# A change to a kernel

A Trainium2 kernel in raw Bass. Each change is traced through the code before it is run; then its result is given, and at the end why.

## The inputs

From the reference program:

~~~python
D_MODEL = 1024
BATCH = 1
SEQ = 1024
DEPTH = 2
CHUNK = 64
HEAD_DIM = 64
A_Q_HEADS = 8
A_KV_HEADS = 2
A_WINDOW = 128
A_WINDOW_CHUNKS = A_WINDOW // CHUNK
B_HEADS = 8
SB_BLOCK = 128
C_HEADS = 16
C_LEFT_CHUNKS = 8
C_REL_CLIP = 256
C_REL_SIZE = (CHUNK - 1) + C_REL_CLIP + 1
T5_BUCKETS = 32
T5_MAX_DIST = 128
N_GROUPS = 4
EXPERTS_PER_GROUP = 8
N_EXPERTS = N_GROUPS * EXPERTS_PER_GROUP
D_EXPERT = 512
MOE_TOP_K = 2
MOE_BLOCK = 128
DEEPNORM_ALPHA = (2 * DEPTH) ** 0.25
DEEPNORM_BETA = (8 * DEPTH) ** -0.25
LN_EPS = 1e-5
NEG_INF = -1e30
N_EVEN = (DEPTH + 1) // 2
N_ODD = DEPTH // 2
A_Q_W = A_Q_HEADS * HEAD_DIM
A_KV_W = A_KV_HEADS * HEAD_DIM
B_W = B_HEADS * HEAD_DIM
AB_SPLIT_SIZES = (A_Q_W, A_KV_W, A_KV_W, B_W, B_W, B_W)
AB_IN = sum(AB_SPLIT_SIZES)
AB_OUT = A_Q_W + B_W
C_W = C_HEADS * HEAD_DIM
kernel_name = "hybrid_swa_stickbreak_chunkattn_hmoe"
_drawn_inputs = setup_inputs
def setup_inputs(seed: int = 0) -> dict:
    key = jax.random.key(seed)
    ks = jax.random.split(key, 18)
    f32 = jnp.float32
    nrm = lambda k, shape, sc: jax.random.normal(k, shape, f32) * sc
    return {
        "x": nrm(ks[0], (BATCH, SEQ, D_MODEL), 1.0),
        "ab_w_in": nrm(ks[1], (N_EVEN, D_MODEL, AB_IN), D_MODEL ** -0.5),
        "ab_w_out": nrm(ks[2], (N_EVEN, AB_OUT, D_MODEL), AB_OUT ** -0.5 * DEEPNORM_BETA),
        "ab_sinks": nrm(ks[3], (N_EVEN, A_Q_HEADS), 0.5),
        "t5_bias": nrm(ks[4], (T5_BUCKETS, A_Q_HEADS), 0.5),
        "c_w_in": nrm(ks[5], (N_ODD, D_MODEL, 3 * C_W), D_MODEL ** -0.5),
        "c_w_out": nrm(ks[6], (N_ODD, C_W, D_MODEL), C_W ** -0.5 * DEEPNORM_BETA),
        "c_rel_bias": nrm(ks[7], (N_ODD, C_HEADS, C_REL_SIZE), 0.5),
        "ln_gain": 1.0 + nrm(ks[8], (DEPTH, 2, D_MODEL), 0.02),
        "ln_bias": nrm(ks[9], (DEPTH, 2, D_MODEL), 0.02),
        "moe_w_group": nrm(ks[10], (DEPTH, D_MODEL, N_GROUPS), D_MODEL ** -0.5),
        "moe_b_group": nrm(ks[11], (DEPTH, N_GROUPS), 0.01),
        "moe_w_router": nrm(ks[12], (DEPTH, N_GROUPS, D_MODEL, EXPERTS_PER_GROUP), D_MODEL ** -0.5),
        "moe_b_router": nrm(ks[13], (DEPTH, N_GROUPS, EXPERTS_PER_GROUP), 0.01),
        "moe_w_gate": nrm(ks[14], (DEPTH, N_EXPERTS, D_MODEL, D_EXPERT), D_MODEL ** -0.5),
        "moe_w_up": nrm(ks[15], (DEPTH, N_EXPERTS, D_MODEL, D_EXPERT), D_MODEL ** -0.5),
        "moe_w_down": nrm(ks[16], (DEPTH, N_EXPERTS, D_EXPERT, D_MODEL), D_EXPERT ** -0.5 * DEEPNORM_BETA),
    }
def setup_inputs(seed=0):
    import zlib
    import numpy as np
    out = dict(_drawn_inputs(seed))
    spreads = {}
    factors = {'ab_sinks': 25.416,
     'c_rel_bias': 2.957,
     'moe_b_group': 17.033,
     'moe_b_router': 7.258,
     't5_bias': 2.956}
    for name, (base, spread) in spreads.items():
        noise = np.random.default_rng([zlib.crc32(name.encode()), seed]).standard_normal(out[name].shape)
        drawn = base * np.exp(spread * noise) if base else spread * noise
        out[name] = jnp.asarray(drawn.astype(out[name].dtype))
    for name, factor in factors.items():
        out[name] = (out[name] * factor).astype(out[name].dtype)
    return out
~~~

## The kernel

This version passes the check below. Parts that the changes do not touch are left out, as marked.

~~~python
import math
from contextlib import ExitStack
import numpy as np
import concourse.bass as bass
import concourse.mybir as mybir
F32 = mybir.dt.float32
F32R = mybir.dt.float32r
BF16 = mybir.dt.bfloat16
I32 = mybir.dt.int32
ALU = mybir.AluOpType
ACT = mybir.ActivationFunctionType
AX = mybir.AxisListType
P = 128
SEQ = 1024
D = 1024
TILES = SEQ // P
CH = D // P
DH = 64
BANK = 512
CHUNK = 64
ALPHA = 4 ** 0.25
LN_EPS = 1e-5
NEG = -1e30
GROUPS, PER_GROUP = 4, 8
EXPERTS = GROUPS * PER_GROUP
FF = 512
FCH = FF // P
PAIRS = 2 * SEQ
EXTRA = PAIRS // P - 1
BLOCKS = EXPERTS + EXTRA
NO_ROW = 4 * PAIRS
LINE_A, LINE_C = 384, 768
SLOT_W = 4096
KB = 256
AT_X_HI, AT_X_LO, AT_ROWS, AT_WORK = 0, 32, 64, 96
# ... lines 36 to 69 left out
        self.index = {(j.m, j.pair.n): i for i, j in enumerate(self.jobs)}
# ... lines 71 to 132 left out
    def __init__(self, eng, sem, base=0):
        self.eng, self.sem, self.base, self.n = eng, sem, base, 0
    def link(self, ins):
        self.n += 1
        ins.then_inc(self.sem, 1)
        self.eng.wait_ge(self.sem, self.base + self.n)
def build(nc, x, ab_w_in, ab_w_out, ab_sinks, t5_bias, c_w_in, c_w_out, c_rel_bias, ln_gain, ln_bias,
          moe_w_group, moe_b_group, moe_w_router, moe_b_router, moe_w_gate, moe_w_up, moe_w_down, out):
    ctx = ExitStack()
    with ctx:
# ... lines 143 to 147 left out
        lines_a_dram = nc.dram_tensor("bias_lines_a", [8, LINE_A], F32)
# ... lines 149 to 152 left out
        ident = sb("ident", [P, P])
        psum = ctx.enter_context(nc.psum_tensor("psum", [P, 8 * BANK], F32))
        def bank(b, n=1):
            return psum[:, b * BANK:(b + n) * BANK]
# ... lines 157 to 159 left out
        w_pair = sb("w_pair", [P, 2, TILES])
        slot_rows = sb("slot_rows", [P, BLOCKS, 2], I32)
        plan = sb("plan", [P, EXTRA + 2], I32)
        stats = sb("stats", [P, 4, 20])
# ... lines 164 to 172 left out
        def place(kb, elements, dt=F32):
            names[0] += 1
            assert kb * 1024 + elements * (2 if dt == BF16 else 4) <= ARENA_KB * 1024
            return nc.alloc_sbuf_tensor_at(f"arena_{names[0]}", [P, elements], dt, offset=arena0 + int(kb * 1024))[:]
# ... lines 177 to 189 left out
        def sems(*names):
            made = [nc.alloc_semaphore(n) for n in names]
            phase_sems.extend(made)
            return made
# ... lines 194 to 286 left out
                    def keep_tile(t):
                        for g in (2 * t, 2 * t + 1):
                            act.wait_ge(turned, g + 1)
                            split_hi(act, cols_of(x_hi, g % 2, g // 2), by_chunk(g % 4)).then_inc(hi_kept, 1)
# ... lines 291 to 310 left out
                    def keep_tile(t):
                        for g in (2 * t, 2 * t + 1):
                            dve.wait_ge(hi_kept, g + 1)
                            split_lo(dve, cols_of(x_lo, g % 2, g // 2), by_chunk(g % 4),
                                     cols_of(x_hi, g % 2, g // 2)).then_inc(lo_kept, 1)
# ... lines 316 to 337 left out
                def tensor(pe, project):
                    def turn_tile(t):
                        pe.wait_ge(x_in[t], 16)
                        for g in (2 * t, 2 * t + 1):
                            if g >= 4:
                                pe.wait_ge(lo_kept, g - 3)
                            transpose_group(pe, bank(g % 4), rows_all[:, g // 2, :], 4 * (g % 2), 4, CH
                                            ).then_inc(turned, 1)
                    def first_halves(i):
                        for part in range(2):
                            project(i, 0, part)
                    pe.wait_ge(ident_ready, 2)
                    for t in range(5):
                        turn_tile(t)
                    first_halves(0)
                    turn_tile(5)
                    first_halves(1)
                    turn_tile(6)
                    first_halves(2)
                    turn_tile(7)
                    pe.wait_ge(lo_kept, 2 * TILES)
                self.half_ready = lambda pe: pe.wait_ge(lo_kept, TILES)
                self.sync, self.gpsimd, self.scalar, self.vector, self.tensor = sync, gpsimd, scalar, vector, tensor
        def attention(layer, lead):
# ... lines 362 to 417 left out
            B_TURN, B_PROJ, B_OUT = 4, 6, 7
# ... lines 419 to 440 left out
            def _(sp):
                def fetch_bias(n):
                    pair = plan.pairs[n]
                    if n == 0:
                        sp.wait_ge(lines_a_out if pair.kind == "a" else lines_c_out, 16)
                    for h in range(2):
                        need(sp, s_read[h], TILES * (n - 1))
                    for h in range(2):
                        head = pair.p + 4 * h if pair.kind == "a" else 2 * pair.p + h
                        rows = (bias_rows(lines_a_dram, LINE_A, head, width) if pair.kind == "a" else
                                bias_rows(lines_c_dram, LINE_C, head, width))
                        sp.dma_start(bias[n % 2][h], rows).then_inc(bias_in[n % 2], 16)
                lead.sync(sp)
                fetch_bias(0)
                for n in range(len(plan.pairs)):
                    for at, i in enumerate(plan.fills[n]):
                        sp.wait_ge(lo_ready, i if plan.slot[i - 1] == plan.slot[i] else 1)
                        fetch_job(sp, layer, i)
                        if at == 0 and n + 1 < n_soft:
                            fetch_bias(n + 1)
                sp.wait_ge(proj_done, 2 * len(plan.jobs))
                for c in range(4):
                    fetch_out(sp, layer, c)
            @block.tensor
            def _(pe):
                def project(i, g, part):
                    steps = ((w_hi[w_slot(i)], x_hi), (w_hi[w_slot(i)], x_lo), (w_lo[w_slot(i)], x_hi))
                    for a in range(12 * part, 12 * part + 12):
# ... lines 469 to 477 left out
                        mm = pe.matmul(job_bank(i, g), w[:, c * P:(c + 1) * P], xs[:, c, half_cols(g)],
# ... lines 479 to 499 left out
                def turn(s, h, what):
# ... lines 501 to 505 left out
                    for b in range(4 * g, min(pair.blocks[t], 4 * g + 4)):
                        mm = pe.transpose(bank(B_TURN + h)[:, (b - 4 * g) * P:(b - 4 * g + 1) * P],
                                          probs_of(s, h)[:, b * P:(b + 1) * P], ident[:])
                    mm.then_inc(t_ready[h], 1)
                def turn_values(s, h):
# ... lines 511 to 513 left out
                    for j in range(4):
                        mm = pe.transpose(bank(B_TURN + h)[:, j * P:(j + 1) * P],
                                          v_t[:, (4 * h + j) * P:(4 * h + j + 1) * P], ident[:])
                    mm.then_inc(t_ready[h], 1)
                def apply(s):
# ... lines 519 to 524 left out
                    for b in range(pair.blocks[t]):
                        for h in range(2):
                            mm = pe.matmul(bank(B_OUT)[DH * h:DH * (h + 1), (t % 4) * P:(t % 4 + 1) * P],
# ... lines 528 to 530 left out
                    mm.then_inc(o_ready, 1)
# ... lines 532 to 555 left out
            def keep_turned(eng, copy, s, h, what):
                pair, t = plan.at(s)
                a, b = (0, min(pair.blocks[t], 4) * P) if what == "low" else (BANK, pair.blocks[t] * P)
                eng.wait_ge(t_ready[h], plan.group[s][what] + 1)
                need(eng, o_ready, s - 1)
                copy(probs_t[s % 2][h][:, a:b], bank(B_TURN + h)[:, 0:b - a]).then_inc(t_copied[h], 1)
            def free_for(eng, i):
# ... lines 563 to 567 left out
                elif job.m == K and plan.before(n) is not None:
                    for h in range(2):
                        eng.wait_ge(s_ready[h], TILES * (plan.before(n) + 1))
            @block.scalar
            def _(act):
# ... lines 573 to 577 left out
                def keep_half(i, g):
# ... lines 579 to 584 left out
                    if job.m == Q:
                        act.mul(q_hi[b][:, cols], job_bank(i, g), DH ** -0.5).then_inc(hi_kept, 1)
                    elif job.m == K:
                        act.copy(k_hi[kv][:, cols], job_bank(i, g)).then_inc(hi_kept, 1)
                    if g == 1 and plan.first <= i + 2 < len(plan.jobs):
                        split_w(i + 2)
                def keep_values(s, h):
                    pair, _ = plan.at(s)
                    act.wait_ge(t_ready[h], plan.group[s]["values"] + 1)
                    if plan.before(pair.n) is not None:
                        act.wait_ge(o_ready, TILES * (plan.before(pair.n) + 1))
                    act.copy(v_r[pair.kv][:, half_cols(h)], bank(B_TURN + h)).then_inc(t_copied[h], 1)
                def soft(s, h):
# ... lines 598 to 602 left out
                    act.activation(probs_a[s % 2][h][:, 0:ahead + nk], biased[h][:, 0:ahead + nk], ACT.Exp,
                                   bias=low[s % 2][h], scale=-1.0, accum_out=rowsum[s % 2][h]
# ... lines 605 to 640 left out
            def _(dve):
                chain = Chain(dve, dve_seq)
# ... lines 643 to 645 left out
                def keep_half(i, g):
# ... lines 647 to 651 left out
                    else:
                        dve.wait_ge(hi_kept, plan.nth_split[i, g] + 1)
# ... lines 654 to 659 left out
                    else:
                        old = [n for m, n in plan.index if m == V and n < job.pair.n]
                        if old:
                            for h in range(2):
                                dve.wait_ge(t_ready[h], plan.group[TILES * max(old)]["values"] + 1)
# ... lines 665 to 685 left out
                def scale(s):
                    pair, t = plan.at(s)
                    for h in range(2):
                        dve.wait_ge(e_ready[h], s + 1)
                        ins = dve.reciprocal(recip[s % 2][h], rowsum[s % 2][h])
                    chain.link(ins)
                    for h in range(2):
                        mine = probs_of(s, h)[:, 0:pair.blocks[t] * P]
                        dve.tensor_scalar(mine, mine, recip[s % 2][h], None, ALU.mult).then_inc(p_ready[h], 1)
# ... lines 695 to 743 left out
            def _(pool):
                lead.gpsimd(pool)
                chain = Chain(pool, pool_seq)
                for n in range(n_soft):
                    pool.wait_ge(bias_in[n % 2], 32 * (n // 2 + 1))
                    first = CHUNK if n_a else 0
                    for h in range(2):
                        if first:
                            pool.memset(bias[n % 2][h][0:CHUNK, width - first:width], NEG)
                        pool.memset(bias[n % 2][h][0:CHUNK, 0:CHUNK], NEG)
                        ins = pool.memset(bias[n % 2][h][CHUNK:P, width - first - CHUNK:width], NEG)
                    ins.then_inc(bias_ready, 1)
                if has_b:
                    pool.wait_ge(lo_ready, 3)
                    pool.wait_ge(bias_ready, n_soft)
                    chain.link(pool.memset(floor, 0.0))
                    chain.link(pool.affine_select(out=floor[:, SEQ - P:SEQ], in_=floor[:, SEQ - P:SEQ],
                                                  compare_op=ALU.is_gt, fill=1.0, base=0,
                                                  pattern=[[-1, P]], channel_multiplier=1))
                    for h in range(2):
                        pool.wait_ge(t_ready[h], plan.groups_to(soft_steps - 1))
                    for h in range(2):
                        ins = pool.memset(left[h][:, SEQ:SEQ + 1], 1.0)
                    ins.then_inc(consts_ready, 1)
                    pool.wait_ge(consts_ready, 1)
                    for s in range(soft_steps, plan.steps):
                        pair, t = plan.at(s)
                        nk = pair.blocks[t] * P
                        for h in range(2):
                            pool.wait_ge(left_ready[h], s - soft_steps + 1)
                            pool.wait_ge(t_ready[h], plan.groups_to(s - 1))
                            pool.tensor_tensor(probs_b[h][:, 0:nk], left[h][:, SEQ - nk + 1:SEQ + 1],
                                               left[h][:, SEQ - nk:SEQ], ALU.subtract).then_inc(p_ready[h], 1)
        def norm_begin(dve, rows, t, chain, var_ready):
            st = stats[:, t % 4, :]
            dve.bn_stats(st[:, 0:6], rows[:, 0:BANK])
            chain.link(dve.bn_stats(st[:, 6:12], rows[:, BANK:D]))
            chain.link(dve.bn_aggr(st[:, 12:14], st[:, 0:12]))
            dve.tensor_scalar(st[:, 14:15], st[:, 13:14], LN_EPS, None, ALU.add).then_inc(var_ready, 1)
        def norm_root(act, t, var_ready, root_ready):
            st = stats[:, t % 4, :]
            act.wait_ge(var_ready, t + 1)
            act.activation(st[:, 15:16], st[:, 14:15], ACT.Sqrt).then_inc(root_ready, 1)
        def norm_scale(dve, t, chain, root_ready, scale_ready):
            st = stats[:, t % 4, :]
            dve.wait_ge(root_ready, t + 1)
            chain.link(dve.reciprocal(st[:, 16:17], st[:, 15:16]))
            dve.tensor_scalar(st[:, 17:18], st[:, 12:13], st[:, 16:17], -1.0, ALU.mult, ALU.mult
                              ).then_inc(scale_ready, 1)
        def norm_apply(act, rows, t, scale_ready, normed):
            st = stats[:, t % 4, :]
            act.wait_ge(scale_ready, t + 1)
            act.activation(rows, rows, ACT.Identity, bias=st[:, 17:18], scale=st[:, 16:17]).then_inc(normed, 1)
        def norm_gain(eng, rows, gain, t, normed, gained):
            eng.wait_ge(normed, t + 1)
            eng.tensor_tensor(rows, rows, gain, ALU.mult).then_inc(gained, 1)
        def norm_shift(pool, rows, shift, t, gained, shifted):
            pool.wait_ge(gained, t + 1)
            pool.tensor_tensor(rows, rows, shift, ALU.add).then_inc(shifted, 1)
        AT_W_HI, AT_W_LO = AT_WORK + 12, AT_WORK + 44
        class MixerOut:
            def __init__(self, layer, moe):
# ... lines 806 to 811 left out
                (x_in, par_in, gain_in, yh_kept, yl_kept, wh_ready, wl_ready, mix_ready, added, var_ready, root_ready,
                 normed, x_turned, x_kept, x1_out, log_ready, log_kept, chain_sem, chosen_sent, rank_ready, ones_sent,
                 list_done, slots_ready, exp_sent, exp_done, count_done, extra_sent, extra_done, extras_ready) = sems(
# ... lines 815 to 822 left out
                T, G, E = TILES, GROUPS, EXPERTS
# ... lines 824 to 844 left out
                ended = pen(EXTRA * E).rearrange("p (j e) -> p j e", j=EXTRA)
# ... lines 846 to 848 left out
                B_TURN, B_LOG, B_LIST, B_COUNT, B_EXTRA = 4, 6, 7, 3, 3
                def rank_bank(g):
                    return bank(B_LIST if g == 0 else g - 1)
                def sync(sp):
# ... lines 853 to 877 left out
                    for t in range(T):
                        sp.wait_ge(normed, t + 1)
                        sp.dma_start(x1_dram[t * P:(t + 1) * P, :], rows_all[:, t, :]).then_inc(x1_out, 16)
                    sp.wait_ge(mix_ready, T)
                def tensor(pe):
                    def router(t):
                        pe.wait_ge(normed, t + 1)
                        if t >= 1:
                            pe.wait_ge(x_kept, t)
                        for half in range(2):
                            mm = transpose_group(pe, bank(B_TURN + half), rows_all[:, t, :], 4 * half, 4, CH)
                        mm.then_inc(x_turned, 1)
                    def route_logits(t):
# ... lines 891 to 895 left out
                        for c in range(CH):
                            mm = pe.matmul(bank(B_LOG)[:, 0:G + E], x_t[:, c * P:(c + 1) * P], w_route[:, c, :],
                                           start=(c == 0), stop=(c == CH - 1))
                        mm.then_inc(log_ready, 1)
                    def ranks(g):
                        pe.wait_ge(chosen_sent, g + 1)
                        if g > 0:
                            pe.wait_ge(added, T)
                        for i, t in enumerate(ROUTE_GROUPS[g]):
                            cols = rank_bank(g)[:, i * E:(i + 1) * E]
                            mm = pe.matmul(cols, before_bf[:], chosen[:, t, :], start=True, stop=(t == 0))
                            if t > 0:
                                mm = pe.matmul(cols, ones_bf[:], so_far[:, t, :], start=False, stop=True)
                        mm.then_inc(rank_ready, 1)
                    def lists(g):
                        for i in range(2 * len(ROUTE_GROUPS[g])):
                            f = ENTRY[g] + i
                            pe.wait_ge(ones_sent, f + 1)
                            mm = pe.matmul(bank(B_LIST)[:, 0:E], at_slot[:, i, :], at_block[:, i, :],
                                           start=(f == 0), stop=(f == ENTRIES - 1), skip_group_check=True)
                        mm.then_inc(list_done, 1)
# ... lines 917 to 921 left out
                    def quarter(t, q):
                        half = q // 2
                        for a in range(12 * (q % 2), 12 * (q % 2) + 12):
                            mm = product(t, half, a % CH, a // CH)
                        return mm
                    for c in range(CH):
                        for k in range(3):
# ... lines 929 to 935 left out
                            for t in range(2):
                                for half in range(2):
                                    mm = product(t, half, c, k, skip_group_check=True)
                                if k == 2 and c == CH - 1:
                                    mm.then_inc(mix_ready, 1)
                    for t in range(2, T):
                        turned = 0 if t == 2 else t - 1
                        pe.wait_ge(added, t - 1)
# ... lines 944 to 969 left out
                def list_extras(pe):
                    for f in range(ENTRIES):
                        pe.wait_ge(extra_sent, 1)
                        mm = pe.matmul(bank(B_EXTRA)[:, 0:EXTRA], at_slot_x[:, f, :], at_block_x[:, f, :],
                                       start=(f == 0), stop=(f == ENTRIES - 1))
                    mm.then_inc(extra_done, 1)
# ... lines 976 to 1000 left out
                def vector(dve):
                    chain = Chain(dve, chain_sem)
# ... lines 1003 to 1008 left out
                    def norm(t):
                        rows, st = rows_all[:, t, :], stats[:, t % 4, :]
# ... lines 1011 to 1013 left out
                        dve.scalar_tensor_tensor(out=rows, in0=rows, scalar=ALPHA, in1=bank(2 * (t % 2), 2),
                                                 op0=ALU.mult, op1=ALU.add).then_inc(added, 1)
                        dve.wait_ge(added, t + 1)
# ... lines 1017 to 1021 left out
                        dve.wait_ge(root_ready, t + 1)
                        L(dve.reciprocal(st[:, 16:17], st[:, 15:16]))
                        dve.scalar_tensor_tensor(out=rows, in0=rows, scalar=st[:, 16:17], in1=gain_bias[:, 1, :],
                                                 op0=ALU.mult, op1=ALU.add).then_inc(normed, 1)
# ... lines 1026 to 1029 left out
                    def choose(g):
# ... lines 1031 to 1055 left out
                        for i in range(nt):
                            ins = dve.tensor_tensor(se[:, i, :].rearrange("p (g e) -> p g e", g=G),
# ... lines 1058 to 1071 left out
                        ins = dve.tensor_tensor(chosen[:, ts, :], ones[0], ones[1], ALU.add)
                        for t in group[:-1]:
                            L(ins)
                            ins = dve.tensor_tensor(so_far[:, t + 1, :], so_far[:, t, :], chosen[:, t, :], ALU.add)
                        ins.then_inc(chosen_sent, 1)
                        dve.wait_ge(chosen_sent, g + 1)
                        t = group[-1]
                        ins = dve.tensor_tensor(so_far[:, t + 1, :], so_far[:, t, :], chosen[:, t, :], ALU.add)
                        if g == len(ROUTE_GROUPS) - 1:
                            ins.then_inc(chosen_sent, 1)
                        else:
                            L(ins)
                    def select(g):
# ... lines 1085 to 1095 left out
                        for i in range(2 * nt):
                            f = f0 + i
                            dve.tensor_scalar(at_slot[:, i, :], iota_cols[:], rank[:, f:f + 1], None, ALU.is_equal)
                            dve.tensor_scalar(at_block[:, i, :], down_cols[:], key[:, f:f + 1], pair_id[:, f:f + 1],
                                              ALU.is_equal, ALU.mult).then_inc(ones_sent, 1)
# ... lines 1101 to 1136 left out
                    dve.tensor_tensor(gap, m2, m1, ALU.subtract).then_inc(exp_sent, 1)
                    dve_links[0] = chain.n
                def pair_weights(dve):
                    chain = Chain(dve, chain_sem, dve_links[0])
# ... lines 1141 to 1149 left out
                def plan_extras(dve):
                    chain = Chain(dve, chain_sem, dve_links[0])
# ... lines 1152 to 1166 left out
                def mark_extras(dve):
                    chain = Chain(dve, chain_sem, dve_links[0])
                    L = chain.link
                    L(dve.tensor_scalar(blk, rank, float(P), None, ALU.is_ge))
                    for k in range(2, SEQ // P):
                        L(dve.scalar_tensor_tensor(out=blk, in0=rank, scalar=float(k * P), in1=blk,
                                                   op0=ALU.is_ge, op1=ALU.add))
                    L(dve.scalar_tensor_tensor(out=rank_in, in0=blk, scalar=-float(P), in1=rank,
                                               op0=ALU.mult, op1=ALU.add))
                    L(dve.tensor_tensor(work_x, one, start.unsqueeze(1).to_broadcast([P, ENTRIES, E]), ALU.mult))
                    L(dve.tensor_reduce(col, work_x, AX.X, ALU.add))
                    L(dve.tensor_scalar(none, blk, 0.0, float(NO_ROW), ALU.is_equal, ALU.mult))
                    L(dve.tensor_tensor(col, col, blk, ALU.add))
                    L(dve.scalar_tensor_tensor(out=col, in0=col, scalar=-1.0, in1=none, op0=ALU.add, op1=ALU.add))
# ... lines 1181 to 1183 left out
                    dve.tensor_tensor(at_block_x, at_block_x,
                                      pair_id[:].unsqueeze(2).to_broadcast([P, ENTRIES, EXTRA]), ALU.mult)
# ... lines 1186 to 1188 left out
                    dve_links[0] += chain.n
                def keep_extras(dve):
                    chain = Chain(dve, chain_sem, dve_links[0])
                    L = chain.link
                    dve.wait_ge(extra_done, 1)
                    marked = bank(B_EXTRA)[:, 0:EXTRA]
                    L(dve.tensor_scalar(empty_x[:, 0:EXTRA], marked, 0.0, float(NO_ROW), ALU.is_equal, ALU.mult))
                    L(dve.scalar_tensor_tensor(out=listed_x[:, 0:EXTRA], in0=marked, scalar=-1.0,
                                               in1=empty_x[:, 0:EXTRA], op0=ALU.add, op1=ALU.add))
# ... lines 1198 to 1207 left out
        ln_pars = place(176, 2 * D).rearrange("p (k n) -> p k n", k=2)
        ln_in = lasting_sems("ln_in")[0]
        class Moe:
            def __init__(self, layer):
# ... lines 1212 to 1219 left out
                self.sems = [nc.alloc_semaphore(s + self.n) for s in names]
# ... lines 1221 to 1223 left out
                self.raw = [place(AT_GATE, SLOT_W), place(0, SLOT_W), place(16, SLOT_W)]
                self.w_hi = [place(32 + 16 * w, SLOT_W, F32R) for w in range(3)]
                self.w_lo = [place(80 + 16 * w, SLOT_W, F32R) for w in range(3)]
                self.src = [moe_w_gate[layer].rearrange("e (p c) f -> e p (c f)", c=CH),
                            moe_w_up[layer].rearrange("e (p c) f -> e p (c f)", c=CH),
                            moe_w_down[layer].rearrange("e (p c) n -> e p (c n)", c=FCH)]
            def prime(self, pool):
                res_free = self.sems[-1]
                prime(pool, self.sems + self.extra_sems + [res_free])
            def fetch_half(self, sp, e, w, s, sem=None):
                cols = slice(s * SLOT_W // 2, (s + 1) * SLOT_W // 2)
                sp.dma_start(self.raw[w][:, cols], self.src[w][bass.ds(e, 1), :, cols].rearrange("o p n -> (o p) n")
# ... lines 1236 to 1239 left out
            def run(self, before, combine):
                n = self.n
                (hi0, hi1, hi2, lo0, lo1, lo2, gate_done, up_done, down_done, xt_ready,
                 xh_kept, xl_kept, act_ready, h_ready, ht_ready, hh_kept, hl_kept, y_act, y_dve, rows_ready,
                 res_free) = self.sems
                (x_raw, x_hi_w, x_w, x_idx, x_row, x_turn, x_colh, x_cols, x_up, x_act, x_h, x_ht, x_hth, x_htl,
                 x_down, x_y) = self.extra_sems
                phase_sems.extend(self.sems + self.extra_sems)
                rows_in0, rows_in1, y_out0, y_out1, x_rows_in, x_out, rows_sent = sems(
# ... lines 1249 to 1252 left out
                B_GATE, B_UP, B_XT, B_HT, B_Y = (0, 1), 2, 3, 5, 6
                pen = Pen(128)
                w_hi, w_lo = self.w_hi, self.w_lo
                rows = [pen(D) for _ in range(2)]
# ... lines 1257 to 1267 left out
                def extra_blocks(eng, body):
                    count = eng.value_load(plan[0:1, EXTRA:EXTRA + 1], min_val=0, max_val=EXTRA)
                    with eng.If(count > 0):
                        with eng.Fori(0, EXTRA) as j:
                            with eng.If(j < count):
# ... lines 1273 to 1276 left out
                def column(block, k):
                    return slot_rows[:, bass.ds(block, 1), k:k + 1].rearrange("p o k -> p (o k)")
                def mm_in(pe, w, b, o, wait_hi, wait_lo):
                    wait_hi()
                    for k, (cs, ws) in enumerate(((c_hi[b], w_hi[w]), (c_lo[b], w_hi[w]), (c_hi[b], w_lo[w]))):
                        if k == 2:
                            wait_lo()
                        for c in range(CH):
                            mm = pe.matmul(bank(o), cs[:, c * P:(c + 1) * P], ws[:, c * FF:(c + 1) * FF],
                                           start=(k == 0 and c == 0), stop=(k == 2 and c == CH - 1))
                    return mm
                def mm_down(pe, wait_hi, wait_lo):
                    wait_hi()
                    for k, (hs, ws) in enumerate(((h_hi, w_hi[DOWN]), (h_lo, w_hi[DOWN]), (h_hi, w_lo[DOWN]))):
                        if k == 2:
                            wait_lo()
                        for s in range(2):
                            for c in range(FCH):
                                mm = pe.matmul(bank(B_Y + s), hs[:, c * P:(c + 1) * P],
                                               ws[:, c * D + s * BANK:c * D + (s + 1) * BANK],
                                               start=(k == 0 and c == 0), stop=(k == 2 and c == FCH - 1),
                                               skip_group_check=True)
                    return mm
                def turn_rows(pe, b):
                    for g in range(2):
                        mm = transpose_group(pe, bank(B_XT + g), rows[b], 4 * g, 4, CH)
                    return mm
                block = open_block()
                @block.sync
                def _(sp):
                    before.sync(sp)
                    for w in (1, 2):
                        self.fetch(sp, 0, w)
                    sp.wait_ge(lo_ready[GATE], 1 + 2)
                    self.fetch(sp, 1, GATE)
                    def refill(w, e):
                        for s in range(2):
                            sp.wait_ge(lo_ready[w], 1 + 2 * (e - 1) + s + 1)
                            self.fetch_half(sp, e, w, s)
                    for e in range(EXPERTS - 2):
                        refill(UP, e + 1)
                        refill(GATE, e + 2)
                        refill(DOWN, e + 1)
                    refill(UP, EXPERTS - 1)
                    refill(DOWN, EXPERTS - 1)
                    for k, src in enumerate((ln_gain, ln_bias)):
                        sp.dma_start(ln_pars[:, k, :], src[self.layer, 1:2, :].to_broadcast([P, D])
                                     ).then_inc(ln_in, 16)
                    def more(j):
                        e = sp.value_load(plan[0:1, bass.ds(j, 1)], min_val=0, max_val=EXPERTS - 1)
                        sp.wait_ge(x_w, 1 + j)
                        settle(sp)
                        for w in range(3):
                            self.fetch(sp, e, w, x_raw)
                    for w in range(3):
                        sp.wait_ge(lo_ready[w], 1 + 2 * EXPERTS)
                    sp.wait_ge(before.extras_ready, 1)
                    count = extra_blocks(sp, more)
                    sp.wait_ge(x_w, 1 + count)
                    settle(sp)
                    sp.wait_ge(rows_sent, 1)
                    combine.first_rows(sp)
                @block.gpsimd
                def _(pool):
                    def gather(b, token, sem):
                        pool.indirect_dma_start(out=rows[b], out_offset=None, in_=x1_dram,
# ... lines 1343 to 1349 left out
                    for b in range(2):
                        ins = pool.memset(rows[b], 0.0)
                    ins.then_inc(rows_ready, 1)
                    pool.wait_ge(before.x1_out, 16 * TILES)
# ... lines 1354 to 1388 left out
                @block.tensor
                def _(pe):
# ... lines 1391 to 1407 left out
                    def step(e, i, b, last):
                        if not last:
# ... lines 1410 to 1419 left out
                        if last:
# ... lines 1421 to 1450 left out
                @block.scalar
                def _(act):
# ... lines 1453 to 1462 left out
                    act.wait_ge(before.x1_out, 16 * TILES)
# ... lines 1464 to 1466 left out
                    def step(e, i, b, last):
# ... lines 1468 to 1470 left out
                        if not last:
# ... lines 1472 to 1475 left out
                        if not last:
# ... lines 1477 to 1484 left out
                        act.copy(res[b][:, 0:BANK], bank(B_Y)).then_inc(y_act, 1)
# ... lines 1486 to 1501 left out
                @block.vector
                def _(dve):
# ... lines 1504 to 1515 left out
                    dve.wait_ge(before.x1_out, 16 * TILES)
# ... lines 1517 to 1521 left out
                    def step(e, i, b, last):
                        if not last:
# ... lines 1524 to 1528 left out
                        dve.tensor_tensor(hid, act_g, bank(B_UP), ALU.mult).then_inc(h_ready, 1)
                        if not last:
# ... lines 1531 to 1533 left out
                        if not last:
# ... lines 1535 to 1537 left out
                        elif not last:
# ... lines 1539 to 1543 left out
                        dve.tensor_copy(res[b][:, BANK:2 * BANK], bank(B_Y + 1)).then_inc(y_dve, 1)
                    each(step)
                    def more(j):
                        for w in range(3):
                            dve.wait_ge(x_hi_w, 1 + 3 * j + w + 1)
                            ins = split_lo(dve, w_lo[w], self.raw[w], w_hi[w])
                        ins.then_inc(x_w, 1)
                        dve.wait_ge(x_colh, 1 + j + 1)
                        split_lo(dve, c_lo[0], bank(B_XT, 2), c_hi[0]).then_inc(x_cols, 1)
                        dve.wait_ge(x_act, 1 + j + 1)
                        dve.tensor_tensor(hid, act_g, bank(B_UP), ALU.mult).then_inc(x_h, 1)
                        dve.wait_ge(x_hth, 1 + j + 1)
                        split_lo(dve, h_lo, bank(B_HT), h_hi).then_inc(x_htl, 1)
                        dve.wait_ge(x_down, 1 + j + 1)
                        dve.tensor_copy(res[0], bank(B_Y, 2)).then_inc(x_y, 1)
                    before.keep_extras(dve)
                    dve.wait_ge(y_out[0], 8 * EXPERTS)
                    extra_blocks(dve, more)
        rows_in = lasting_sems(*[f"sum_rows{b}" for b in range(4)])
        class Combine:
            def __init__(self, layer):
                self.layer, self.last = layer, layer == 1
                self.firsts = [place(AT_WORK + kb, D) for kb in (44, 62, 70, 32)]
                self.seconds = [place(AT_WORK + kb, D) for kb in (48, 66, 74, 40)]
                self.rows = [place(AT_ROWS + 4 * t, D) for t in range(TILES)]
            def fetch_rows(self, sp, t):
                both = o_dram[2 * t * P:2 * (t + 1) * P, :].rearrange("(p k) d -> p k d", k=2)
                sp.dma_start(self.firsts[t % 4], both[:, 0, :]).then_inc(rows_in[t % 4], 16)
                sp.dma_start(self.seconds[t % 4], both[:, 1, :]).then_inc(rows_in[t % 4], 16)
                sp.dma_start(self.rows[t], x1_dram[t * P:(t + 1) * P, :]).then_inc(rows_in[t % 4], 16)
            def rows_here(self, eng, t):
                eng.wait_ge(rows_in[t % 4], 48 * (2 * self.layer + t // 4 + 1))
            def first_rows(self, sp):
                for t in range(2):
                    self.fetch_rows(sp, t)
            def begin(self):
# ... lines 1580 to 1592 stand in the diff
                        if t >= 4:
                            sp.wait_ge(summed, t - 3)
                        self.fetch_rows(sp, t)
# ... lines 1596 to 1644 stand in the diff
                        keep_tile(6)
                        keep_half(1, 0)
                        keep_tile(7)
                def vector(dve, split_w=None, keep_half=None):
                    chain = Chain(dve, chain_sem)
                    def keep_tile(t):
                        for g in (2 * t, 2 * t + 1):
# ... lines 1652 to 1677 stand in the diff
                            transpose_group(pe, bank(g % 2), rows[t], 4 * (g % 2), 4, CH).then_inc(turned, 1)
# ... lines 1679 to 1686 stand in the diff
                    turn_tile(6)
                    first_halves(2)
                    turn_tile(7)
                    pe.wait_ge(lo_kept, 2 * TILES)
                self.half_ready = lambda pe: pe.wait_ge(lo_kept, TILES)
                self.sync, self.gpsimd, self.scalar, self.vector, self.tensor = sync, gpsimd, scalar, vector, tensor
                return self
            def run(self):
                self.begin()
                block = open_block()
                @block.sync
                def _(sp):
                    self.sync(sp)
                @block.gpsimd
                def _(pool):
                    self.gpsimd(pool)
                @block.scalar
                def _(act):
                    self.scalar(act)
# ... lines 1706 to 1711 stand in the diff
            with ctx2:
                f(*a)
            past_sems.extend(phase_sems)
            phase_sems.clear()
        ctx2 = None
        lead = Load
        for layer in range(2):
            phase(lambda: attention(layer, lead()))
            moe, combine = Moe(layer), Combine(layer)
            phase(lambda: moe.run(MixerOut(layer, moe), combine))
            lead = combine.begin
        phase(combine.run)
_INS = ["x", "ab_w_in", "ab_w_out", "ab_sinks", "t5_bias", "c_w_in", "c_w_out", "c_rel_bias", "ln_gain", "ln_bias",
        "moe_w_group", "moe_b_group", "moe_w_router", "moe_b_router", "moe_w_gate", "moe_w_up", "moe_w_down"]
def kernel(**inputs):
    import concourse.bacc as bacc
    from concourse.bass_utils import run_bass_kernel_spmd
    nc = bacc.Bacc("TRN2", target_bir_lowering=False, num_devices=1)
    arrays, args = {}, []
    for name in _INS:
        a = np.ascontiguousarray(inputs[name])
        arrays[f"in_{name}"] = a
        args.append(nc.dram_tensor(f"in_{name}", a.shape, mybir.dt.from_np(a.dtype), kind="ExternalInput").ap())
    out = nc.dram_tensor("out_rows", (1, SEQ, D), F32, kind="ExternalOutput").ap()
    build(nc, *args, out)
    r = run_bass_kernel_spmd(nc, [arrays], core_ids=[0])
    return r.results[0]["out_rows"]
~~~

## The check

Each version is built for the chip and then run in the instruction-level simulator with its race detector on. The run must end, and the outputs must be finite and agree with the reference within bounds. A version can fail by a data race, a semaphore race, a deadlock, NaN or inf, wrong values, a read of memory that it has not written, or a refusal by the build. The simulator fills memory that was never written with NaN and refuses most reads of bytes that still belong to an earlier tile.

## Change 1, to the kernel above

~~~diff
--- before.py
+++ after.py
@@ -1580,13 +1580,26 @@
                 layer, last, rows = self.layer, self.last, self.rows
                 firsts, seconds = self.firsts, self.seconds
                 n = f"_c{layer}"
-                (scaled, summed, added, var_ready, root_ready, scale_ready, normed, gained, shifted, turned, hi_kept,
-                 lo_kept, out_done, chain_sem) = sems(*[s + n for s in (
+                (scaled, summed, added, var_ready, root_ready, scale_ready, normed, gained, shifted, ended, turned,
+                 hi_kept, lo_kept, out_done, chain_sem) = sems(*[s + n for s in (
                      "scaled", "summed", "added", "var_ready", "root_ready", "scale_ready", "normed", "gained",
-                     "shifted", "turned", "hi_kept", "lo_kept", "out_done", "chain")])
+                     "shifted", "ended", "turned", "hi_kept", "lo_kept", "out_done", "chain")])
                 dst = out[0] if last else x2_dram
+                diagonals = [[place(AT_WORK + 78 + 0.5 * (2 * b + k), P) for k in range(2)] for b in range(3)]
+                whole = (3, TILES - 1) if last else (TILES - 1,)
+                shared = [t for t in range(TILES) if t not in whole]
                 def sum_banks(t):
-                    return bank(2 + 2 * (t % 2), 2)
+                    return bank(2 + 2 * (t % 3), 2)
+                def tile_ended(eng, t):
+                    if t in whole:
+                        eng.wait_ge(ended, whole.index(t) + 1)
+                    else:
+                        eng.wait_ge(shifted, shared.index(t) + 1)
+                def tile_normed(eng, t):
+                    if t in whole:
+                        eng.wait_ge(ended, whole.index(t) + 1)
+                    else:
+                        eng.wait_ge(normed, shared.index(t) + 1)
                 def sync(sp):
                     for t in range(2, TILES):
                         self.rows_here(sp, t - 2)
@@ -1596,49 +1609,65 @@
                         if 3 <= t < 6 and not last:
                             fetch_job(sp, 1, t - 3)
                     for t in range(TILES):
-                        sp.wait_ge(shifted, t + 1)
+                        tile_ended(sp, t)
                         sp.dma_start(dst[t * P:(t + 1) * P, :], rows[t]).then_inc(out_done, 16)
                     sp.wait_ge(out_done, 16 * TILES)
                 def gpsimd(pool):
                     pool.wait_ge(ln_in, 32 * (layer + 1))
-                    for t in range(TILES):
-                        norm_gain(pool, rows[t], ln_pars[:, 0, :], t, normed, gained)
-                        norm_shift(pool, rows[t], ln_pars[:, 1, :], t, gained, shifted)
-                def scale_first(act, t):
-                    self.rows_here(act, t)
-                    if t >= 2:
-                        act.wait_ge(added, t - 1)
-                    act.mul(sum_banks(t), firsts[t % 4], w_pair[:, 0, t:t + 1]).then_inc(scaled, 1)
+                    for i, t in enumerate(shared):
+                        pool.wait_ge(normed, i + 1)
+                        pool.tensor_tensor(rows[t], rows[t], ln_pars[:, 0, :], ALU.mult).then_inc(gained, 1)
+                        pool.wait_ge(gained, i + 1)
+                        pool.tensor_tensor(rows[t], rows[t], ln_pars[:, 1, :], ALU.add).then_inc(shifted, 1)
+                def scale(act, t):
+                    if t >= 3:
+                        act.wait_ge(summed, t - 2)
+                    for k in range(2):
+                        ins = act.mul(diagonals[t % 3][k], ident[:], w_pair[:, k, t:t + 1])
+                    ins.then_inc(scaled, 1)
                 def act_norm(act, t):
+                    st = stats[:, t % 4, :]
                     norm_root(act, t, var_ready, root_ready)
-                    norm_apply(act, rows[t], t, scale_ready, normed)
+                    if t not in whole:
+                        act.wait_ge(scale_ready, shared.index(t) + 1)
+                        act.activation(rows[t], sum_banks(t), ACT.Identity, bias=st[:, 17:18], scale=st[:, 16:17]
+                                       ).then_inc(normed, 1)
                 def add(dve, t):
-                    dve.wait_ge(scaled, t + 1)
-                    dve.scalar_tensor_tensor(out=sum_banks(t), in0=seconds[t % 4],
-                                             scalar=w_pair[:, 1, t:t + 1], in1=sum_banks(t),
-                                             op0=ALU.mult, op1=ALU.add).then_inc(summed, 1)
                     dve.wait_ge(summed, t + 1)
-                    dve.scalar_tensor_tensor(out=rows[t], in0=rows[t], scalar=ALPHA, in1=sum_banks(t),
+                    dve.scalar_tensor_tensor(out=sum_banks(t), in0=rows[t], scalar=ALPHA, in1=sum_banks(t),
                                              op0=ALU.mult, op1=ALU.add).then_inc(added, 1)
                 def moments(dve, chain, t):
                     dve.wait_ge(added, t + 1)
-                    norm_begin(dve, rows[t], t, chain, var_ready)
+                    norm_begin(dve, sum_banks(t), t, chain, var_ready)
+                def finish(dve, chain, t):
+                    st = stats[:, t % 4, :]
+                    if t not in whole:
+                        dve.wait_ge(root_ready, t + 1)
+                        chain.link(dve.reciprocal(st[:, 16:17], st[:, 15:16]))
+                        dve.tensor_scalar(st[:, 17:18], st[:, 12:13], st[:, 16:17], -1.0, ALU.mult, ALU.mult
+                                          ).then_inc(scale_ready, 1)
+                        return
+                    chain.link(dve.scalar_tensor_tensor(out=sum_banks(t), in0=sum_banks(t), scalar=st[:, 12:13],
+                                                        in1=ln_pars[:, 0, :], op0=ALU.subtract, op1=ALU.mult))
+                    dve.wait_ge(root_ready, t + 1)
+                    chain.link(dve.reciprocal(st[:, 16:17], st[:, 15:16]))
+                    dve.scalar_tensor_tensor(out=rows[t], in0=sum_banks(t), scalar=st[:, 16:17],
+                                             in1=ln_pars[:, 1, :], op0=ALU.mult, op1=ALU.add).then_inc(ended, 1)
                 def scalar(act, split_w=None, keep_half=None):
                     def keep_tile(t):
                         for g in (2 * t, 2 * t + 1):
                             act.wait_ge(turned, g + 1)
                             split_hi(act, cols_of(x_hi, g % 2, g // 2), by_chunk(g % 2)).then_inc(hi_kept, 1)
-                    scale_first(act, 0)
+                    for t in range(3):
+                        scale(act, t)
                     for t in range(TILES):
-                        if t + 1 < TILES:
-                            scale_first(act, t + 1)
-                        if t >= 1:
-                            act_norm(act, t - 1)
+                        act_norm(act, t)
+                        if t + 3 < TILES:
+                            scale(act, t + 3)
                         if t >= 3 and not last:
                             keep_tile(t - 3)
                         if 4 <= t < 7 and not last:
                             split_w(t - 4)
-                    act_norm(act, TILES - 1)
                     if not last:
                         keep_tile(5)
                         keep_half(0, 0)
@@ -1652,26 +1681,39 @@
                             dve.wait_ge(hi_kept, g + 1)
                             split_lo(dve, cols_of(x_lo, g % 2, g // 2), by_chunk(g % 2),
                                      cols_of(x_hi, g % 2, g // 2)).then_inc(lo_kept, 1)
+                    dve.wait_ge(ln_in, 32 * (layer + 1))
                     for t in range(TILES):
                         add(dve, t)
                         if t >= 1:
-                            norm_scale(dve, t - 1, chain, root_ready, scale_ready)
+                            finish(dve, chain, t - 1)
                         moments(dve, chain, t)
-                        if t >= 3 and not last:
-                            keep_tile(t - 3)
+                        if t >= 4 and not last:
+                            keep_tile(t - 4)
                         if 4 <= t < 7 and not last:
                             split_w(t - 4)
-                    norm_scale(dve, TILES - 1, chain, root_ready, scale_ready)
+                    finish(dve, chain, TILES - 1)
                     if not last:
+                        keep_tile(4)
                         keep_tile(5)
                         keep_half(0, 0)
                         keep_tile(6)
                         keep_half(1, 0)
                         keep_half(2, 0)
                         keep_tile(7)
-                def tensor(pe, project):
+                def weigh(pe, t):
+                    pe.wait_ge(scaled, t + 1)
+                    self.rows_here(pe, t)
+                    if t >= 3:
+                        tile_normed(pe, t - 3)
+                    for k, src in enumerate((firsts[t % 4], seconds[t % 4])):
+                        for half in range(2):
+                            mm = pe.matmul(bank(2 + 2 * (t % 3) + half), diagonals[t % 3][k],
+                                           src[:, half * BANK:(half + 1) * BANK], start=(k == 0), stop=(k == 1),
+                                           skip_group_check=True)
+                    mm.then_inc(summed, 1)
+                def tensor(pe, project=None):
                     def turn_tile(t):
-                        pe.wait_ge(shifted, t + 1)
+                        tile_ended(pe, t)
                         for g in (2 * t, 2 * t + 1):
                             if g >= 2:
                                 pe.wait_ge(lo_kept, g - 1)
@@ -1679,8 +1721,18 @@
                     def first_halves(i):
                         for part in range(2):
                             project(i, 0, part)
-                    for t in range(5):
-                        turn_tile(t)
+                    if last:
+                        for t in range(TILES):
+                            weigh(pe, t)
+                        return
+                    weigh(pe, 0)
+                    weigh(pe, 1)
+                    for t in range(TILES):
+                        if t + 2 < TILES:
+                            weigh(pe, t + 2)
+                        if t >= 3:
+                            turn_tile(t - 3)
+                    tile_normed(pe, 5)
                     first_halves(0)
                     turn_tile(5)
                     first_halves(1)
@@ -1706,6 +1758,9 @@
                 @block.vector
                 def _(dve):
                     self.vector(dve)
+                @block.tensor
+                def _(pe):
+                    self.tensor(pe)
         def phase(f, *a):
             nonlocal ctx2
             ctx2 = ExitStack()
~~~

### Trace

1. The diff, in order.
   - Semaphores: `ended` is added to the `sems(...)` list.
   - New buffers: six `diagonals` at `AT_WORK + 78 + 0.5 * (2 * b + k)`, each `P` fp32 elements.
   - `whole` is `(3, 7)` on the last layer and `(7,)` otherwise; `shared` holds the rest. `sum_banks(t)` moves from `t % 2` to `t % 3`, so banks 2 to 7.
   - `tile_ended` and `tile_normed` are new wait helpers; the output DMA waits on `tile_ended`.
   - gpsimd: gain and shift over `shared`, still reading both halves of `ln_pars`.
   - scalar: `scale` builds two diagonals from `ident` and `w_pair`. `act_norm` reads PSUM and writes `rows[t]`.
   - vector: `add` writes PSUM, `norm_begin` reads PSUM, `finish` is new, and a wait on `ln_in` is added. `keep_tile` is delayed by one tile.
   - tensor: `weigh` forms the weighted sum by matmul. `run` gains a tensor block.

2. Semaphore names. The unpacking has `shifted, ended, turned, hi_kept, lo_kept, out_done, chain_sem`. The strings have "shifted", "ended", "turned", "hi_kept", "lo_kept", "out_done", "chain". They match in order, 15 against 15.

3. Matmul operands and groups. `diagonals[t % 3][k]` is a 128x128 fp32 SBUF operand and `src[:, half * BANK:...]` is 128x512 fp32. The output is one bank, which the PSUM page of the Trainium skill gives as the limit. For t=0 the order is k=0 into banks 2 and 3 with `start`, then k=1 into banks 2 and 3 with `stop`. Each bank holds one open group, so no clear of another group occurs. A diagonal is symmetric, so its transpose gives the same weights.

4. Does `weigh(t)` overwrite a bank still being read? `if t >= 3: tile_normed(pe, t - 3)` guards it. On layer 0 at t=3 this waits `normed >= 1`, set by ACT after reading banks 2 and 3 of tile 0. DVE's moment reads precede that through `var_ready`, the root and `scale_ready`. On the last layer at t=6, tile 3 is in `whole`, so `ended >= 1`, set by DVE after its final read of those banks. The reuse is ordered.

5. Do the diagonals get reused safely between ACT and PE? `scale(t)` for t>=3 waits `summed >= t - 2`. At t=3 that is `summed >= 1`, raised by the last matmul of tile 0, which reads `diagonals[0]`. At t=7 it is `summed >= 5`, the end of tile 4, which used slot 1. The ACT to PE pair is ordered.

6. Projection banks on layer 0. `first_halves(0)` now follows `tile_normed(pe, 5)`; tile 5 is in banks 6 and 7. The body of `job_bank` is left out. Printed `B_PROJ = 6` is consistent with those banks, and this wait releases them. No conflict is shown.

7. Liveness at the first trips. ACT issues `scale` 0, 1 and 2, PE weighs 0, 1 and 2, and DVE adds tile 0 on `summed >= 1`. ACT `act_norm(0)` needs `var_ready`, then `scale_ready >= 1`. DVE issues that in `finish(0)` after `add(1)`, which needs `summed >= 2`; this needs `scaled >= 2`, already raised, and tile 1's `rows_here`. Middle trip: `add(4)` needs `weigh(4)`, which needs `normed >= 2`; `finish(1)` was issued before `moments(2)`. On layer 0, `weigh(t + 2)` precedes `turn_tile(t - 3)` and DVE's `keep_tile` is one tile later; `weigh(7)` waits `normed >= 5`, which comes from `finish(4)` at trip t=5, after `keep_tile(0)` at t=4. PE issued `turn_tile(0)` at its t=3, before `weigh(6)`. No cycle is found.

8. Who owns the bytes of the diagonals? With `AT_WORK = 96`, the base is 96 + 78 = 174 KB. One diagonal is 128 x 4 = 512 bytes, or 0.5 KB.
   - b=0: 174.0 and 174.5.
   - b=1: 175.0 and 175.5.
   - b=2: 176.0 and 176.5, ending at 177.0.
   
   The neighbour below is `seconds` at `AT_WORK + 74`, 170 to 174 KB, so it is clear. Above stands `ln_pars = place(176, 2 * D)`, which covers 176 to 184 KB, with the gain `ln_pars[:, 0, :]` at 176 to 180. Both names go through `place` in the same arena, whose only printed check is the upper bound. So `diagonals[2]` lies on gain columns 0 to 255.

9. Is `ln_pars` dead while `diagonals[2]` is written? No. It is filled in the Moe phase by `sp.dma_start(ln_pars[:, k, :], ...).then_inc(ln_in, 16)`. The new code reads it after `pool.wait_ge(ln_in, 32 * (layer + 1))` and `dve.wait_ge(ln_in, ...)`. ACT has no printed wait on `ln_in` before `scale(2)`, so its writes at 176 to 177 KB are not held behind that DMA by any printed line of this phase. Whether an unprinted end of the previous block covers the DMA is not shown.

10. Is the overlap at least ordered against the gain readers? Middle trip, t=2: ACT runs `act_norm(2)`, which raises `normed` to 3, then `scale(5)`, which writes `diagonals[2]` after only `summed >= 3`. Pool at i=2 waits `normed >= 3` and reads `ln_pars[:, 0, :]`. ACT waits on neither `gained` nor `shifted`. The read at 176 to 177 KB and the write of the same bytes run on two engines with nothing between them. The same holds for tile 1, when Pool is late. Layer 0 has it too, since `shared` contains 2 there and on the last layer.

11. Even in a favourable order, the gain in columns 0 to 255 would be diagonal values, mostly 0. The outputs would be finite but far off. That is a second consequence, seen only at the end of the run.

12. Weighing. The PSUM banks, group flags and diagonal rotation close by their waits. The third diagonal pair shares 1 KB with the live layer-norm gain, and `scale(5)` against Pool's gain multiply of tile 2 is unordered on every schedule, in the first Combine. With the race detector on, this should be reported before any comparison of values. The forecast is a data race, with wrong values as the alternative should the detector miss it.

Verdict before the run: it fails with a data race (chance of passing: 4 in 100).

### Result

The version failed with a data race.

~~~text
RaceCondition: Single-core race (core 0)
WRITE(arena_148_12794) without proper synchronization with prior op WRITE(arena_21_69) that updates ln_in to 16, but this WRITE only waited on ln_in >= 0. The prior op is SDMA packets on HWDGE queue of SP (qSPDynamicHW) engines 0,1,2,3,4,5,6,7,8,9,10,11,12,13,14,15 (#268 on engine 0).
Prior Instruction I-6010 :  SP DMACopy out=[dt.float32@arena_21_69_set:[[2048, 128], [1, 1024]]] in=[dt.float32@in_ln_gain_set+1024:[[0, 128], [1, 1024]]] queue=qSPDynamicHW mode=Copy oob_is_err=True cce_op=AluOpType.bypass single_packet=False ant_dge_precooked=True  update:S[ln_in]+=16
Current Instruction I-16628 : ACT Activation out=[dt.float32@arena_148_12794_set:[[128, 128], [1, 128]]] in=[dt.float32@ident_set:[[128, 128], [1, 128]], 0, dt.float32@w_pair_set+2:[[16, 128], [1, 1]], 0] func=ActivationFunctionType.Identity 
~~~

## Trying a fix

Steps 8 and 9 found it: ACT's `w_pair_set+2` activation is `scale(2)`, writing `arena_148_12794` over gain buffer `arena_21_69` with `ln_in >= 0`. Only 174 to 176 KB is clear, so two diagonal pairs must rotate, with reuse waits to match. DVE's `split_w` likely deadlocks too.

~~~diff
--- before.py
+++ after.py
@@ -1586,5 +1586,5 @@
                      "shifted", "ended", "turned", "hi_kept", "lo_kept", "out_done", "chain")])
                 dst = out[0] if last else x2_dram
-                diagonals = [[place(AT_WORK + 78 + 0.5 * (2 * b + k), P) for k in range(2)] for b in range(3)]
+                diagonals = [[place(AT_WORK + 78 + 0.5 * (2 * b + k), P) for k in range(2)] for b in range(2)]
                 whole = (3, TILES - 1) if last else (TILES - 1,)
                 shared = [t for t in range(TILES) if t not in whole]
@@ -1621,8 +1621,8 @@
                         pool.tensor_tensor(rows[t], rows[t], ln_pars[:, 1, :], ALU.add).then_inc(shifted, 1)
                 def scale(act, t):
-                    if t >= 3:
-                        act.wait_ge(summed, t - 2)
+                    if t >= 2:
+                        act.wait_ge(summed, t - 1)
                     for k in range(2):
-                        ins = act.mul(diagonals[t % 3][k], ident[:], w_pair[:, k, t:t + 1])
+                        ins = act.mul(diagonals[t % 2][k], ident[:], w_pair[:, k, t:t + 1])
                     ins.then_inc(scaled, 1)
                 def act_norm(act, t):
@@ -1659,10 +1659,10 @@
                             act.wait_ge(turned, g + 1)
                             split_hi(act, cols_of(x_hi, g % 2, g // 2), by_chunk(g % 2)).then_inc(hi_kept, 1)
-                    for t in range(3):
+                    for t in range(2):
                         scale(act, t)
                     for t in range(TILES):
                         act_norm(act, t)
-                        if t + 3 < TILES:
-                            scale(act, t + 3)
+                        if t + 2 < TILES:
+                            scale(act, t + 2)
                         if t >= 3 and not last:
                             keep_tile(t - 3)
@@ -1690,6 +1690,6 @@
                         if t >= 4 and not last:
                             keep_tile(t - 4)
-                        if 4 <= t < 7 and not last:
-                            split_w(t - 4)
+                        if 5 <= t < 8 and not last:
+                            split_w(t - 5)
                     finish(dve, chain, TILES - 1)
                     if not last:
@@ -1708,5 +1708,5 @@
                     for k, src in enumerate((firsts[t % 4], seconds[t % 4])):
                         for half in range(2):
-                            mm = pe.matmul(bank(2 + 2 * (t % 3) + half), diagonals[t % 3][k],
+                            mm = pe.matmul(bank(2 + 2 * (t % 3) + half), diagonals[t % 2][k],
                                            src[:, half * BANK:(half + 1) * BANK], start=(k == 0), stop=(k == 1),
                                            skip_group_check=True)
~~~

The four diagonals end at 176 KB, and `scale(t)` waits for tile `t - 2`. `act_norm(0)` needs only two scaled tiles, so the start stays live. In the failing order DVE's `split_w(0)` at t=4 likely needs ACT's half, which follows `act_norm(4)` and thus `finish(4)` at DVE's t=5, a deadlock; one trip later breaks it. Hidden `split_w` and `job_bank` bodies leave some risk, but a pass is expected. Chance of passing: 80 in 100.

The patched version passed the check.

The pass confirms the placement: four diagonals end at 176 KB, below the gain. The cure gives up the third pair, so ACT prepares one tile less ahead. That "Only 174 to 176 KB is clear", so that two pairs "must rotate", is not shown: `firsts` and `seconds` also leave 148 to 158 KB, and whether weight buffers from `AT_W_LO`, 140 KB, take those bytes in this phase stands in left-out lines. The `split_w` hunk guessed at left-out bodies and was not tested alone; the patched version was not run on a chip.

## Why change 1 failed

The deciding rule is in the code: `place` names fixed bytes and asserts only the upper limit. Before the change Combine's printed buffers ended at 174 KB, and only gpsimd, behind its `ln_in` wait, touched the gain there. A wait on `ln_in` alone would leave the overlap.

A chip would be harmed even with the DMA landed: ACT, strict FIFO, overwrites gain columns 0 to 255 before Pool's first multiply (not run).

The trace in hindsight. The forecast was right, and step 8 decided it. Step 7's "No cycle is found" is not established, because it left out `split_w`. On layer 0 ACT calls `split_w(0)` at t=4 after `act_norm(4)`, which waits `scale_ready >= 5` from `finish(4)`; DVE issues that at t=5, after its own `split_w(0)` at t=4. If that DVE call waits for ACT's high half, as the printed `split_lo` calls do, the two engines deadlock. The bodies of `split_w` are left out and no run reported a deadlock; the patched version moves DVE's call one trip later, which would break such a cycle.

The pair reported is the one that step 9 raised and left open; the run settles its doubt, since nothing that the detector counts orders ACT behind that DMA. Step 12 instead put forward `scale(5)` against Pool's gain read, a real second conflict on the same bytes which no run reports. The patched version has neither, since both come from the placement. The wrong values of step 11 follow from the code but were not reached. Step 6 rested on the left-out body of `job_bank`.

To carry over. When a change places new buffers at fixed arena offsets, work out the start and end of each and compare them with every buffer still in use in the same arena, including those filled by a DMA in an earlier phase. Bytes may be shared only where the old contents are no longer needed and the earlier accesses are ordered before the new write, as by waits or explicit drains.
